# A change to a kernel

A Trainium2 kernel in Tile. Each change is traced through the code before it is run; then its result is given, and at the end why.

## The inputs

From the reference program:

~~~python
D_MODEL = 1024
BATCH = 1
SEQ = 1024
DEPTH = 1
CHUNK = 64
N_META = 16
Q_BLOCK = 128
EPS = 1e-6
NEG_INF = -1e30
ROPE_BASE = 10000.0
FOX_HEADS = 8
FOX_HEAD_DIM = D_MODEL // (2 * FOX_HEADS)
FOX_WIDTH = FOX_HEADS * FOX_HEAD_DIM
MLA_HEADS = 8
MLA_NOPE_DIM = 64
MLA_ROPE_DIM = 32
MLA_V_DIM = D_MODEL // (2 * MLA_HEADS)
MLA_Q_RANK = D_MODEL // 4
MLA_KV_RANK = D_MODEL // 8
MLA_QK_DIM = MLA_NOPE_DIM + MLA_ROPE_DIM
MLA_WIDTH = MLA_HEADS * MLA_V_DIM
D_MIX = FOX_WIDTH + MLA_WIDTH
IN_SPLITS = (FOX_WIDTH, FOX_WIDTH, FOX_WIDTH, FOX_HEADS, FOX_WIDTH,
             MLA_Q_RANK, MLA_KV_RANK, MLA_ROPE_DIM, MLA_WIDTH)
D_IN = sum(IN_SPLITS)
kernel_name = "hybrid_fox_mla_parallel_heads"
_drawn_inputs = setup_inputs
def setup_inputs(seed: int = 0) -> dict:
    key = jax.random.key(seed)
    ks = jax.random.split(key, 14)
    n = jax.random.normal
    f32 = jnp.float32
    return {
        "x": n(ks[0], (BATCH, SEQ, D_MODEL), f32),
        "meta": n(ks[1], (N_META, D_MODEL), f32),
        "norm_pre": 1.0 + 0.05 * n(ks[2], (DEPTH, D_MODEL), f32),
        "norm_post": 1.0 + 0.05 * n(ks[3], (DEPTH, D_MODEL), f32),
        "w_in": n(ks[4], (DEPTH, D_MODEL, D_IN), f32) * D_MODEL ** -0.5,
        "b_f": 2.0 + 0.5 * n(ks[5], (DEPTH, FOX_HEADS), f32),
        "q_norm": 1.0 + 0.05 * n(ks[6], (DEPTH, MLA_Q_RANK), f32),
        "w_uq": n(ks[7], (DEPTH, MLA_Q_RANK, MLA_HEADS * MLA_QK_DIM), f32) * MLA_Q_RANK ** -0.5,
        "kv_norm": 1.0 + 0.05 * n(ks[8], (DEPTH, MLA_KV_RANK), f32),
        "w_ukv": n(ks[9], (DEPTH, MLA_KV_RANK, MLA_HEADS * (MLA_NOPE_DIM + MLA_V_DIM)), f32) * MLA_KV_RANK ** -0.5,
        "w_out": n(ks[10], (DEPTH, D_MIX, D_MODEL), f32) * D_MIX ** -0.5,
    }
def setup_inputs(seed=0):
    import zlib
    import numpy as np
    out = dict(_drawn_inputs(seed))
    spreads = {}
    factors = {'q_norm': 5.054, 'kv_norm': 3.14}
    for name, (base, spread) in spreads.items():
        noise = np.random.default_rng([zlib.crc32(name.encode()), seed]).standard_normal(out[name].shape)
        drawn = base * np.exp(spread * noise) if base else spread * noise
        out[name] = __import__('jax').numpy.asarray(drawn.astype(out[name].dtype))
    for name, factor in factors.items():
        out[name] = (out[name] * factor).astype(out[name].dtype)
    return out
~~~

## The kernel

This version passes the check below. Parts that the changes do not touch are left out, as marked.

~~~python
# ... lines 1 to 5 stand in the diff
from concourse._compat import with_exitstack
from concourse.masks import make_identity
F32 = mybir.dt.float32
F32R = mybir.dt.float32r
BF16 = mybir.dt.bfloat16
F16 = mybir.dt.float16
I32 = mybir.dt.int32
AF = mybir.ActivationFunctionType
ALU = mybir.AluOpType
AX = mybir.AxisListType
PSUM = bass.MemoryType.PSUM
DRAM = bass.MemoryType.DRAM
P = 128
D = 1024
S = 1024
NM = 16
L = NM + S
NC = D // P
NT = S // P
H = 8
HD = 64
# ... lines 27 to 29 left out
CHUNKS = ((0, 346), (346, 346), (692, 348))
XA = NM + S // 2
XCHUNKS = ((0, 264), (264, 264), (XA, 512))
HALVES = ((0, 512), (512, 512))
COL_FQ, COL_FK, COL_FV, COL_F, COL_FG = 0, 512, 1024, 1536, 1544
COL_CQ, COL_CKV, COL_KR, COL_MG = 2056, 2312, 2440, 2472
@with_exitstack
def hybrid_kernel(ctx, tc, x, meta, norm_pre, norm_post, w_in, b_f, q_norm, w_uq, kv_norm, w_ukv, w_out,
                  rope_nat, rope_q, out):
    nc = tc.nc
    V, A, G, T, SY = nc.vector, nc.scalar, nc.gpsimd, nc.tensor, nc.sync
    def pool(name, bufs=1, space=None, side=None):
        kw = {}
        if space is not None:
            kw["space"] = space
        if side is not None:
# ... lines 46 to 63 left out
    G.memset(tri, 0.0)
    G.affine_select(tri, tri, pattern=[[-1, P]], compare_op=ALU.is_ge, fill=MASKED, base=0, channel_multiplier=1)
    blk = const.tile([P, 64], BF16, name="blk")
    G.memset(blk, 0.0)
    G.memset(blk[0:64, :], MASKED)
    zo = const.tile([P, 2], F32, name="zo")
    G.memset(zo, 0.0)
    G.memset(zo[64:65, 1:2], 1.0)
    G.memset(zo[96:97, 1:2], 1.0)
    def fill(eng, t, p0, p1, n, k):
        (A.copy if eng is A else eng.tensor_copy)(t[p0:p1, 0:n], zo[p0:p1, k : k + 1].to_broadcast([p1 - p0, n]))
# ... lines 75 to 77 left out
    G.memset(tiny, 1e-30)
    ones16 = const.tile([P, P], BF16, name="ones16")
    G.memset(ones16, 1.0)
# ... lines 81 to 95 left out
    fw, fw_st = pool("fw", bufs=2, side="right")
# ... lines 97 to 100 left out
    def xT(lo, c, c0, n):
        t, o = (((xAh, xAl), 0), ((xBh, xBl), XA))[c0 >= XA]
        return t[lo][:, c, c0 - o : c0 - o + n]
    def split(raw, hi, lo, hi_eng, lo_eng):
        if hi_eng is A:
            A.copy(hi, raw)
        else:
            hi_eng.tensor_copy(hi, raw)
        lo_eng.tensor_tensor(lo, raw, hi.bitcast(F32), ALU.subtract)
    def rsqrt_mean(pl, ss, n, tag):
        sd = pl.tile([P, n], F32, name="sd", tag=f"sd{tag}", bufs=2)
        A.activation(sd, ss, AF.Sqrt, bias=eps_t)
# ... lines 113 to 115 left out
        V.tensor_scalar(v, ss, EPS, -0.5, ALU.add, ALU.mult)
        V.tensor_tensor(v, v, r0, ALU.mult)
        V.tensor_tensor(v, v, r0, ALU.mult)
        r = pl.tile([P, n], F32, name="r", tag=f"r{tag}", bufs=2)
        V.scalar_tensor_tensor(r, v, 1.5, r0, ALU.add, ALU.mult)
# ... lines 121 to 143 left out
    def load_ukv(k, hi, lo, pl, tag):
        raw = pl.tile([P, 2, H, HD], F32, name="wkr", tag=tag, bufs=2)[:, 0]
        SY.dma_start(raw, wkv[:, k], allow_slow_non_contiguous=True)
        V.tensor_scalar(raw, raw, gkv, None, ALU.mult)
        split(raw, hi, lo, A, V)
        return raw
    xts = {}
    def load_x(t):
# ... lines 152 to 154 left out
            xt = fw.tile([P, D], F32, name=f"xt{t}", tag="wr", bufs=2)
        if t == 0:
            G.memset(xt[0:96, :], 0.0)
# ... lines 158 to 162 left out
    raws = deque()
    def load_w(k, cols):
        pl, tag = ((fw, "wr"), (xa, "wr2"))[k % 2]
        raw = pl.tile([P, 2, 512], F32, name="wraw", tag=tag, bufs=2)
        o = 0
        for c0, n in cols:
            SY.dma_start(raw[:, :, o : o + n], wv[:, 2 * (k % 4) : 2 * (k % 4) + 2, c0 : c0 + n],
                         allow_slow_non_contiguous=True)
            o += n
        raws.append(raw)
    def load_w1(k):
        load_w(k, ((COL_CQ, 416), (COL_F, 8)))
    def load_w2(k):
        load_w(k, ((COL_FV, 512),))
    def split_w1(k):
        raw = raws.popleft()
        split(raw[:, :, 0:W1], w1h[:, 2 * k : 2 * k + 2, :], w1l[:, 2 * k : 2 * k + 2, :], A, V)
    def split_w2(k):
        raw = raws.popleft()
        split(raw, w2h[:, 2 * k : 2 * k + 2, :], w2l[:, 2 * k : 2 * k + 2, :], V, G)
        for c in range(2 * k, 2 * k + 2):
            sq = xa.tile([P, 512], BF16, name="sq", tag="sq", bufs=2)
            A.activation(sq, raw[:, c - 2 * k, :], AF.Square, scale=gcol[:, c : c + 1])
            T.matmul(wsum, ones16, sq, start=c == 0, stop=c == NC - 1)
# ... lines 187 to 190 left out
    def natural_groups(pss, wh, wl, lo, n, c0=0, c1=NC):
        for c in range(c0, c1):
            for t, ps in pss:
                o = ps[:, lo : lo + n]
                T.matmul(o, xh(t, c), wh[:, c, lo : lo + n], start=c == 0, stop=False)
                T.matmul(o, xh(t, c), wl[:, c, lo : lo + n], start=False, stop=False)
                T.matmul(o, xl(t, c), wh[:, c, lo : lo + n], start=False, stop=c == NC - 1)
    def norm(t):
# ... lines 199 to 201 left out
        A.activation(junk, xt, AF.Square, scale=D**-0.5, accum_out=ss)
        r = rsqrt_mean(xs, ss, 1, "x")
        V.scalar_tensor_tensor(xt, xt, r, gB, ALU.mult, ALU.mult)
    def turn(t):
        xt = xts.pop(t)
        for g in range(2):
            pt = ps_t.tile([P, 4, P], F32, name="pt", tag="pt")
            for k in range(4):
                c = 4 * g + k
                T.transpose(pt[:, k, :], xt[:, c * P : (c + 1) * P], ident)
            sl = slice(4 * g, 4 * g + 4)
            if t == 0:
                split(pt, xTmh[:, sl, :], xTml[:, sl, :], A, V)
                split(pt[:, :, 112:128], xAh[:, sl, 0:NM], xAl[:, sl, 0:NM], A, V)
            else:
                split(pt, xT(0, sl, NM + (t - 1) * P, P), xT(1, sl, NM + (t - 1) * P, P), A, V)
    def split_v(src, scale, hi, lo):
        vs = xa.tile([P, H, HD], F32, name="vs", tag="vs", bufs=2)
        V.tensor_tensor(vs, src.rearrange("p (h d) -> p h d", d=HD), scale.rearrange("p (h d) -> p h d", d=HD), ALU.mult)
        A.copy(hi, vs)
        G.tensor_tensor(lo, vs, hi, ALU.subtract)
    def column_scales(ss, n, scale):
        b = xa.tile([P, 512], F32, name="bound", tag="vs", bufs=2)
        A.activation(b, ss, AF.Sqrt, scale=float(n), bias=tiny)
        bits = b.bitcast(I32)
        V.tensor_scalar(bits, bits, 0x7F800000, None, ALU.bitwise_and)
        V.tensor_scalar(bits, bits, -1.0, float(268 << 23), ALU.mult, ALU.add)
        V.tensor_copy(scale, b)
    def inverse_scales(scale, inv):
        pt = ps_t.tile([P, 4], F32, name="pinv", tag="pt")
        for k in range(4):
            T.matmul(pt[:, k : k + 1], scale[:, k * P : (k + 1) * P], ident16[:, 0:1], start=True, stop=True)
        V.tensor_scalar(inv.bitcast(I32), pt.bitcast(I32), -1.0, float(254 << 23), ALU.mult, ALU.add)
    def psa(name):
        return ps_a.tile([P, 512], F32, name=name, tag="psa")
    def latents(t):
        ps = psa("ps1")
        lo = 256 if t == 0 else 0
        natural_groups([(t, ps)], w1h, w1l, lo, W1 - lo)
        latents_out(t, ps)
    def latents_out(t, ps):
# ... lines 243 to 251 left out
        if t > 0:
            V.tensor_scalar(nt[:, 0:256], ps[:, 0:256], r[:, 0:1], 96.0**-0.5, ALU.mult, ALU.mult)
        V.tensor_scalar(nt[:, 256:384], ps[:, 256:384], r[:, 1:2], None, ALU.mult)
# ... lines 255 to 257 left out
        G.tensor_tensor(t1, kr[:, 0:32], rnat[:, t, 0:32], ALU.mult)
        t2 = xs.tile([P, 32], F32, name="t2", tag="t2", bufs=2)
        G.tensor_tensor(t2[:, 0:16], kr[:, 16:32], rnat[:, t, 32:48], ALU.mult)
        G.tensor_tensor(t2[:, 16:32], kr[:, 0:16], rnat[:, t, 48:64], ALU.mult)
        G.tensor_tensor(nt[:, 384:416], t1, t2, ALU.add)
        G.tensor_tensor(nt[:, 416:448], t1, t2, ALU.add)
        G.tensor_copy(fnat[:, t, :], kr[:, 32:40])
        nts[t] = nt
    nts, lts = {}, {}
    def latents_T(t):
        nt = nts.pop(t)
        b0 = 2 if t == 0 else 0
        pt = ps_t.tile([P, 4, P], F32, name="pl", tag="pt")
        for b, c0 in ((0, 0), (1, 128), (2, 256), (3, 320)):
            if b >= b0:
                T.transpose(pt[:, b, :], nt[:, c0 : c0 + P], ident)
        lat = xs.tile([P, 2, 4, P], F32R, name="lat", tag="lat", bufs=1)
        split(pt[:, b0:, :], lat[:, 0, b0:, :], lat[:, 1, b0:, :], A, V)
# ... lines 276 to 281 left out
    def latents_V(t):
        lh, ll = lts.pop(t)
        pv = ps_a.tile([P, 512], F32, name="pv", tag="psa")
        T.matmul(pv, lh, wv_h.rearrange("p h d -> p (h d)"), start=True, stop=False)
        T.matmul(pv, lh, wv_l.rearrange("p h d -> p (h d)"), start=False, stop=False)
        T.matmul(pv, ll, wv_h.rearrange("p h d -> p (h d)"), start=False, stop=True)
# ... lines 288 to 293 left out
        ps = psa("ps2")
# ... lines 295 to 347 left out
    T.matmul(usum, ones16, usq, start=True, stop=True)
# ... lines 349 to 354 left out
    order = [1, 2, 0] + list(range(3, NT + 1))
# ... lines 356 to 375 left out
    V.scalar_tensor_tensor(na, z, -1.0, z, ALU.mult, ALU.min)
# ... lines 377 to 382 left out
    V.scalar_tensor_tensor(ee, uu, 1.0, ee, ALU.subtract, ALU.subtract)
    V.reciprocal(uu, uu)
    V.tensor_tensor(ee, ee, uu, ALU.mult)
    V.tensor_tensor(lu, lu, ee, ALU.subtract)
    V.scalar_tensor_tensor(lu, z, 0.0, lu, ALU.min, ALU.subtract)
# ... lines 388 to 393 left out
    for g in range(3):
        pf = ps_t.tile([P, 4, P], F32, name="pf", tag="pt")
        tt = [t for t in range(4 * g, 4 * g + 4) if t <= NT]
        for k, t in enumerate(tt):
            T.transpose(pf[0:H, k, :], lu[:, t, :], ident)
        if g == 0:
            A.copy(zt[:, 0:NM], pf[0:H, 0, 112:128])
        k0 = 1 if g == 0 else 0
        n = len(tt) - k0
        c0 = NM + (tt[k0] - 1) * P
        A.copy(zt[:, c0 : c0 + n * P], pf[0:H, k0 : k0 + n, :])
    ncum = cu.tile([H, L], F32, name="ncum")
    ones = cu.tile([H, L], F32, name="ones")
    G.memset(ones, 1.0)
    V.tensor_tensor_scan(ncum, ones, zt, 0.0, ALU.mult, ALU.subtract)
    chi = cu.tile([H, L], F32R, name="chi")
    clo = cu.tile([H, L], F32R, name="clo")
    split(ncum, chi, clo, V, V)
    for k, src in enumerate((chi, clo)):
# ... lines 413 to 422 left out
    at, at_st = pool("at", side="left")
    ctx.enter_context(at_st)
    ps_g, ps_g_st = pool("ps_g", bufs=2, space=PSUM)
    ps_s, ps_s_st = pool("ps_s", bufs=2, space=PSUM)
    ps_1, ps_1_st = pool("ps_1", bufs=1, space=PSUM)
    ps_o, ps_o_st = pool("ps_o", bufs=1, space=PSUM)
    for st in (ps_g_st, ps_s_st, ps_1_st, ps_o_st):
        ctx.enter_context(st)
    NBLK = 2 * (NT + 1) + 2
    STEPS = ((7, 0), (6, 1), (5, 2), (4, 3))
    ST = [[stp.tile([P, L], F32R, name=f"st{b}{k}") for k in range(4)] for b in range(2)]
    jobs = deque()
    agenda = {}
    now = [0]
    evacs = deque()
# ... lines 438 to 451 stand in the diff
            if c is None:
                jobs.popleft()
                prepare()
            else:
                credit[0] -= c
    def evacuate():
        while evacs:
            evacs.popleft()()
    def evacuate_later(fn):
        evacuate()
        evacs.append(fn)
    avs = ps_o.tile([P, 2, 2, HD], F32, name="avs")
    LAG = 3
    NPH = 3
    phs = [at.tile([P, NBLK * P], F16, name=f"ph{k}", tag=f"ph{k}", bufs=1) for k in range(NPH)]
    for ph in phs:
        G.memset(ph, 0.0)
    def scores(i, passes, mask, mask_w, s1):
# ... lines 470 to 478 left out
        if i == NT - 1:
            s3 = s1[:, 384:512]
            pieces.append((s3, 912, P))
        for pi, (o, k0, w) in enumerate(pieces):
            last = pi == len(pieces) - 1
            for q, (sta, mov) in enumerate(passes):
                T.matmul(o, sta[:, i * P : (i + 1) * P], mov[:, k0 : k0 + w],
                         start=q == 0, stop=q == len(passes) - 1 and not last)
            if last:
                T.matmul(o[:, w - mask_w : w], ident16, mask, start=False, stop=True)
        return sf, s3
    def peaks(i, sf, s3):
        W = NM + P * (i + 1)
        nb = at.tile([P, 2], F32, name="nb", tag="nb", bufs=4)
        if s3 is None:
# ... lines 494 to 499 left out
    def exponentials(i, sf, s3, nb, pr, sums):
        W = NM + P * (i + 1)
        if s3 is None:
            A.activation(pr, sf[:, 112 : 112 + W], AF.Exp, bias=nb[:, 0:1], accum_out=sums[:, i : i + 1])
        else:
            A.activation(pr[:, 0:912], sf[:, 112:1024], AF.Exp, bias=nb[:, 0:1], accum_out=sums[:, i : i + 1])
            A.activation(pr[:, 912:L], s3, AF.Exp, bias=nb[:, 0:1], accum_out=sums[:, NT : NT + 1])
    def high(i, pr, ph):
        W = NM + P * (i + 1)
        A.activation(ph[:, 112 : 112 + W], pr, AF.Copy, scale=PSCALE)
    def low(i, pr, ph):
        n = i + 1
        W = NM + P * n
        V.scalar_tensor_tensor(ph[:, P + P * n : P + 2 * P * n], pr[:, NM:W], PSCALE, ph[:, P : P + P * n],
                               ALU.mult, ALU.subtract)
        V.scalar_tensor_tensor(ph[:, 96:112], pr[:, 0:NM], PSCALE, ph[:, 112:128], ALU.mult, ALU.subtract)
    def weighted(av, i, pT, vh):
        n = i + 1
        avf = av.rearrange("p t d -> p (t d)")
        for j in range(n + 1):
            p0 = 96 if j == 0 else 0
            T.matmul(avf, pT[p0:P, j, :], Vt[p0:P, j, vh].rearrange("p t d -> p (t d)"), start=j == 0, stop=False)
        for j in range(1, n + 1):
            T.matmul(avf[:, 0:HD], pT[:, n + j, :], Vt[:, j, vh, 0], start=False, stop=j == n)
    def head_end(onat, hh, sums):
        V.tensor_tensor(sums[:, NT - 1 : NT], sums[:, NT - 1 : NT], sums[:, NT : NT + 1], ALU.add)
        rs = at.tile([P, NT], F32, name="rs", tag="rs", bufs=2)
        V.reciprocal(rs, sums[:, 0:NT])
        V.tensor_scalar(rs, rs, 0.5 / PSCALE, None, ALU.mult)
        o = onat[:, :, hh * HD : (hh + 1) * HD]
        G.tensor_tensor(o, o, rs.unsqueeze(2).to_broadcast([P, NT, HD]), ALU.mult)
    extras = {}
    gates = {}
    def pair_end(onat, inv, pr_i, dst=None):
        def half(z):
            ps = ps_g.tile([P, 512], F32, name="pso", tag="g")
            for k in range(4):
                T.transpose(ps[:, k * P : (k + 1) * P], onat[:, 4 * z + k, :], ident)
            og = at.tile([P, 512], F32, name="og", tag="og", bufs=2)
            V.scalar_tensor_tensor(og, ps, inv, gates[pr_i, z], ALU.mult, ALU.mult)
            if dst is None:
                SY.dma_start(og_d[pr_i][:, z * 512 : (z + 1) * 512], og)
# ... lines 542 to 548 stand in the diff
            fn()
    steps = {}
    def step(first):
        now[0] += 1
        n = now[0]
        if first is not None:
            (ia, ib), passes, mask, mask_w, sums = first[0:5]
            s1 = ps_1.tile([P, 512], F32, name="s1", tag="s1") if ib < 3 else None
            sc = [scores(i, passes, mask, mask_w, s1) for i in (ia, ib)]
            nbs = [peaks(i, *x) for i, x in zip((ia, ib), sc)]
            wa, wb = NM + P * (ia + 1), NM + P * (ib + 1)
            pr = at.tile([P, wa + wb], F32, name="pr", tag="pr", bufs=2)
            prs = pr[:, 0:wa], pr[:, wa : wa + wb]
            for i, x, nb, p in zip((ia, ib), sc, nbs, prs):
                exponentials(i, *x, nb, p, sums)
            b0 = (1 + 2 * (ia + 1)) * P
            ph = phs[n % NPH]
            steps[n] = dict(t=(ia, ib), pr=prs, ph=ph, phs=(ph, ph[:, b0:]), b0=b0 // P, rest=first[5:])
        evacuate()
        prev = steps.get(n - 1)
        if prev is not None:
            for i, p, h in zip(prev["t"], prev["pr"], prev["phs"]):
                low(i, p, h)
            prev["pT"] = at.tile([P, NBLK, P], F16, name="pT", tag="pT", bufs=3)
            SY.dma_start_transpose(prev["pT"], prev["ph"])
        if first is not None:
            for i, p, h in zip((ia, ib), prs, steps[n]["phs"]):
                high(i, p, h)
        for fn in agenda.pop(n, ()):
            fn()
        old = steps.pop(n - LAG, None)
        if old is not None:
            (ia, ib), o, pT = old["t"], old["b0"], old["pT"]
            vh, onat, hh, after = old["rest"]
            weighted(avs[:, 1], ia, pT[:, 0:o, :], vh)
            weighted(avs[:, 0], ib, pT[:, o:, :], vh)
            V.tensor_reduce(onat[:, ib : ia + 1 : ia - ib, hh * HD : (hh + 1) * HD], avs.rearrange("p i t d -> p i d t"),
                            AX.X, ALU.add)
            if after is not None:
                after()
    def run_head(head, vh, hh, passes, mask, mask_w, onat, after):
        sums = at.tile([P, NT + 1], F32, name="sums", tag="sums", bufs=2)
        def end():
            head_end(onat, hh, sums)
            if after is not None:
                after()
        total = sum(j[1] for j in jobs if j[0] == head)
        for k, tiles in enumerate(STEPS):
            step((tiles, passes, mask, mask_w, sums, vh, onat, hh, end if k == len(STEPS) - 1 else None))
            work(head, 0.6 * total / len(STEPS))
            extra()
            work(head, 0.4 * total / len(STEPS))
        credit[0] = 1e9
        work(head, 0.0)
        credit[0] = 0.0
        evacuate()
        assert not jobs or jobs[0][0] > head
    wvw = w_in[0].rearrange("(c p) n -> p c n", p=P)
    def load_w(segs, w):
        def load():
            raw = fw.tile([P, NC, P], F32, name="wr", tag="wr", bufs=2)
            o = 0
            for c0, n in segs:
                SY.dma_start(raw[:, :, o : o + n], wvw[:, :, c0 : c0 + n], allow_slow_non_contiguous=True)
                o += n
            w.append(raw)
        def parts():
            hi = fw.tile([P, NC, P], F32R, name="wh", tag="wh")
# ... lines 617 to 623 stand in the diff
            T.matmul(ps[:, 0:n], hi[:, c, :], xT(0, c, c0, n), start=c == 0, stop=False)
            T.matmul(ps[:, 0:n], hi[:, c, :], xT(1, c, c0, n), start=False, stop=False)
            T.matmul(ps[:, 0:n], lo[:, c, :], xT(0, c, c0, n), start=False, stop=c == NC - 1)
            if c in (1, 3, 5):
                yield n / 400.0
    lp, lp_st = pool("lp", side="left")
    ck = [lp.tile([P, L], F32R, name=f"ck{k}") for k in range(2)]
    rq_t = lp.tile([P, S], F32, name="rq_t")
    wk_h = lp.tile([P, H, HD], F32R, name="wk_h")
    wk_l = lp.tile([P, H, HD], F32R, name="wk_l")
    def load_latent(dst, k, b, p0=0):
        SY.dma_start(dst.bitcast(F32), lat_d[k, b, p0:P, L - dst.shape[1] :])
# ... lines 636 to 639 left out
    def fox_proj(h):
        QS, KS, Q2, K2 = ST[h % 2]
        w = []
        def gen():
            for k in range(2):
                SY.dma_start(K2[64 + 32 * k : 65 + 32 * k, :].bitcast(F32), cum_d[k][h : h + 1, :])
            for c0, n in XCHUNKS:
                ps = ps_g.tile([P, 512], F32, name="psq", tag="g")
                yield from chan_group(ps, w, c0, n)
                q0 = max(c0, NM)
                qs = slice(q0 - NM, c0 + n - NM)
                pq = ps[0:64, q0 - c0 : n]
                pk = ps[64:128, 0:n]
                ks = slice(c0, c0 + n)
                A.activation(QS[0:64, qs], pq, AF.Copy, scale=0.125)
                A.activation(Q2[0:64, qs], pq, AF.Copy, scale=0.125)
                A.copy(KS[0:64, ks], pk)
                A.copy(KS[64:128, ks], pk)
                def evac(pq=pq, pk=pk, qs=qs, ks=ks):
                    V.scalar_tensor_tensor(QS[64:128, qs], pq, 0.125, QS[0:64, qs].bitcast(F32), ALU.mult, ALU.subtract)
                    V.tensor_tensor(K2[0:64, ks], pk, KS[0:64, ks].bitcast(F32), ALU.subtract)
                evacuate_later(evac)
# ... lines 662 to 674 stand in the diff
                yield from chan_group(ps, w, NM + 512 * z, 512)
                e = at.tile([P, 512], F32, name="ge", tag="ge", bufs=1)
# ... lines 677 to 683 stand in the diff
                        V.scalar_tensor_tensor(e, e, 1.0, ps, ALU.add, ALU.mult)
                        SY.dma_start(mg_d[p4][:, 512 * z : 512 * z + 512], e)
                evacuate_later(evac)
                yield 1.3
        return 5.15 * len(zs), gen(), prep
    GATES = ((("f", 0, (0, 1)),), (("m", 0, (0,)), ("m", 1, (0,))), (("f", 1, (0, 1)),), (("m", 2, (0,)), ("m", 3, (0,))),
             (("f", 2, (0, 1)),), (("m", 0, (1,)),), (("f", 3, (0, 1)),))
    def fox_jobs(h):
        add_job(h, *fox_proj(h + 1))
        for g in GATES[h]:
# ... lines 694 to 719 stand in the diff
        SY.dma_start(wkr[0], wkv[:, 0], allow_slow_non_contiguous=True)
        SY.dma_start(rq_t, rope_q)
# ... lines 722 to 728 stand in the diff
                for k in range(2):
                    later(1 + k, lambda k=k: load_latent(ck[k], k, 2))
                later(3, load_wk)
                later(4, split_wk)
            if hh == 0:
                onat = at.tile([P, NT, P], F32, name="onat", tag="onat", bufs=2)
            if h < H - 2:
# ... lines 736 to 742 stand in the diff
        xat_st.close()
        mp, mp_st = pool("mp", side="right")
        cqh = mp.tile([P, 2, S], F32R, name="cqh")
        cql = mp.tile([P, 2, S], F32R, name="cql")
        KS3 = [(ST[0][2], ST[0][3]), (mp.tile([P, L], F32R, name="kh2"), mp.tile([P, L], F32R, name="kl2")),
               (ST[1][2], ST[1][3])]
        KSET = (0, 1, 2, 0, 1, 2, 1, 0)
        def load_values(t0, t1):
            for t in range(t0, t1):
                SY.dma_start(Vt[:, t, 0:H], vm_d[t])
        wqv = w_uq[0].rearrange("(c p) (h e) -> p c h e", p=P, e=96)
        def mla_q(h):
            QH, QL = ST[h % 2][0:2]
            w = []
            def load():
                raw = mp.tile([P, 2, P], F32, name="wqr", tag="wqr", bufs=1)
                SY.dma_start(raw[:, :, 0:96], wqv[:, :, h, :], allow_slow_non_contiguous=True)
                SY.dma_start(raw[:, :, 96:112], wqv[:, :, h, 80:96], allow_slow_non_contiguous=True)
                SY.dma_start(raw[:, :, 112:128], wqv[:, :, h, 64:80], allow_slow_non_contiguous=True)
                w.append(raw)
            def parts():
                raw = w[0]
                hi = mp.tile([P, 2, P], F32R, name="wqh", tag="wqh", bufs=2)
                lo = mp.tile([P, 2, P], F32R, name="wql", tag="wql", bufs=2)
                for c in range(2):
# ... lines 768 to 788 stand in the diff
            SY.dma_start(raw, wo_v[:, c, :].rearrange("p (z n) -> p z n", z=2))
            def fn():
                hi, lo = (t[:, 2 * (c % 4) : 2 * (c % 4) + 2, :] for t in hl)
                split(raw, hi, lo, A, G)
# ... lines 793 to 799 stand in the diff
                SY.dma_start(raw[:, 0:n, :], og_d[c0 : c0 + n, :, t * P : (t + 1) * P].rearrange("c p k -> p c k"))
                ogs[t]["raw"] = raw
            def parts():
                raw = ogs[t]["raw"]
                hi = fw.tile([P, NC, P], F32R, name="ogh", tag="wh", bufs=2)
# ... lines 805 to 811 stand in the diff
                T.matmul(ps, hi, wh, start=c == first, stop=False)
# ... lines 813 to 818 stand in the diff
        def early_out(t, z):
            def gen():
                ps = ps_g.tile([P, 512], F32, name="psy", tag="g")
                out_group(ps, ogs[t], z, 0, NE, 0, NE - 1)
                if t >= 6:
                    if z == 0:
                        late[t] = fin.tile([P, D], F32, name=f"late{t}")
                    A.copy(late[t][:, z * 512 : (z + 1) * 512], ps)
                else:
                    ys = at.tile([P, 512], F32, name="ys", tag="ys", bufs=1)
# ... lines 829 to 835 stand in the diff
        def load_cq(c):
            for k in range(2):
                load_latent((cqh, cql)[k][:, c, :], k, c)
        for c in range(2):
            later(1, lambda c=c: load_cq(c))
        for s in range(2):
# ... lines 842 to 850 stand in the diff
        load_rope(2)
        ojobs = deque((t, z) for t in range(NT) for z in range(2))
        NJOBS = (0, 1, 2, 2, 2, 2, 3, 4)
        og7 = ST[0][0], ST[0][1]
        for h in range(H):
            p4, hh = divmod(h, 2)
            if hh == 0:
                onat = at.tile([P, NT, P], F32, name="onatm", tag="onat", bufs=2)
# ... lines 859 to 867 stand in the diff
            if h == H - 1:
                lp_st.close()
                mp_st.close()
                fin, fin_st = pool("fin", side="right")
                ctx.enter_context(fin_st)
                wo2 = fin.tile([P, NC, 512], F32R, name="wo2h"), fin.tile([P, NC, 512], F32R, name="wo2l")
                for c in range(4, 8):
# ... lines 875 to 886 stand in the diff
            run_head(H + h, h, hh, ((QH, KH), (QL, KH), (QH, KL)), blk, 64, onat, last)
    tl, tl_st = pool("tl", side="left")
    ctx.enter_context(tl_st)
# ... lines 890 to 897 stand in the diff
        return pl.tile([P, w], F32, name=name, tag=tag, bufs=bufs)[:, 0:D]
    def load_rows(t):
        if t < 6:
            y1 = row("y1")
            SY.dma_start(y1, y_d[t])
        else:
            y1 = late[t]
        xr = row("xr")
# ... lines 906 to 913 stand in the diff
        else:
            ps = ps_s.tile([P, 2, 512], F32, name="psf", tag="s2")
            pss[t] = ps[:, 0, :], ps[:, 1, :], ps.rearrange("p a b -> p (a b)")
    def products(t, c0, c1):
        for z in range(2):
            out_group(pss[t][z], ogs[t], z, max(c0, NE), c1, NE, 7)
    def final(t, last):
        y1, xr = rows.pop(t)
        nh = 2 if last else 1
        w = D // nh
        ss = tl.tile([P, 2], F32, name="ssm", tag="ssm", bufs=2)
        for k in range(nh):
            sl = slice(k * w, (k + 1) * w)
            V.tensor_tensor(y1[:, sl], pss[t][k if last else 2], y1[:, sl], ALU.add)
            junk = at.tile([P, D], BF16, name="junkm", tag="ge", bufs=1)
# ... lines 929 to 931 left out
        r = rsqrt_mean(tl, ss[:, 0:1], 1, "y")
        for k in range(nh):
            sl = slice(k * w, (k + 1) * w)
            V.scalar_tensor_tensor(y1[:, sl], y1[:, sl], r, gpost[:, sl], ALU.mult, ALU.mult)
            (V if last else G).tensor_tensor(y1[:, sl], y1[:, sl], xr[:, sl], ALU.add)
            SY.dma_start(out[0, t * P : (t + 1) * P, sl], y1[:, sl])
    A.activation(warm, eps_t, AF.Sqrt)
    pss = {}
    order = (0, 1, 6, 7, 2, 3, 4, 5)
    for t in order[:2]:
        load_late(t)
    for t in order[:5]:
        load_rows(t)
    step(None)
# ... lines 946 to 951 stand in the diff
    for k, t in enumerate(order):
        products(t, 7 if k < 2 else 0, 8)
        final(t, t == order[-1])
        if k + 2 < NT:
            load_late(order[k + 2])
        if k + 5 < NT:
            load_rows(order[k + 5])
_INS = ['x', 'meta', 'norm_pre', 'norm_post', 'w_in', 'b_f', 'q_norm', 'w_uq', 'kv_norm', 'w_ukv', 'w_out']
def _rope_tables():
    import numpy as np
    pos = np.arange(L, dtype=np.float32)
    inv = (10000.0 ** (-np.arange(0, 32, 2, dtype=np.float64) / 32.0)).astype(np.float32)
# ... lines 964 to 966 left out
    first = np.zeros((P, 64), np.float32)
    first[96:112] = nat[:NM]
    first[112:128] = nat[:NM]
    nat = np.concatenate([first[None], nat[NM:].reshape(NT, P, 64)], axis=0)
    ct, st = c[NM:].T, s[NM:].T
    q = np.concatenate([np.ones((64, S), np.float32), ct, ct, -st, st], axis=0)
    return np.ascontiguousarray(nat), np.ascontiguousarray(q)
def kernel(**inputs):
    import numpy as _np
    import concourse.bacc as _bacc
    from concourse.bass_utils import run_bass_kernel_spmd as _run
# ... lines 978 to 980 left out
    for name, a in [(n, inputs[n]) for n in _INS] + [("rope_nat", nat), ("rope_q", q)]:
        a = _np.ascontiguousarray(a)
        arrays[f"in_{name}"] = a
        args.append(nc.dram_tensor(f"in_{name}", a.shape, mybir.dt.from_np(a.dtype), kind="ExternalInput").ap())
    o = nc.dram_tensor("out_0", (1, S, D), F32, kind="ExternalOutput").ap()
# ... lines 986 to 989 left out
~~~

## The check

Each version is built for the chip and then run in the instruction-level simulator with its race detector on. The run must end, and the outputs must be finite and agree with the reference within bounds. A version can fail by a data race, a semaphore race, a deadlock, NaN or inf, wrong values, a read of memory that it has not written, or a refusal by the build. The simulator fills memory that was never written with NaN and refuses most reads of bytes that still belong to an earlier tile. Tile gives a tile its slot at its first write; tiles of one tag take their slots in the order in which the code first writes them, while other ready work may be reordered; a deadlock over slots is found when the kernel is built. The race detector takes semaphore waits and drains, with what follows from them, as order. Queue order serves between TensorE's matmuls and transposes, except in the row-tile case below; on another engine it does not order a compute instruction's write after an earlier compute instruction's read, whatever the distance. It also counts as data races, when nothing orders them, two engines on one PSUM bank and 32-partition quadrant, reads included; two matmuls from different row tiles of one tiling mode into one bank and quadrant; and two Pool instructions in which different Q7 cores both read or both write the same 16 partitions, the cores being counted from each operand's start partition. A wait on an engine's compute instruction covers its earlier compute instructions. Most reads of SBUF or PSUM bytes last written under another tensor's name are refused, padding included.

## Change 1, to the kernel above

~~~diff
--- before.py
+++ after.py
@@ -1,5 +1,6 @@
 from collections import deque
 from contextlib import ExitStack
+from itertools import zip_longest
 import concourse.bass as bass
 import concourse.tile as tile
 from concourse import mybir
@@ -438,14 +439,30 @@
     credit = [0.0]
     def later(n, fn):
         agenda.setdefault(now[0] + n, []).append(fn)
-    def add_job(head, cost, gen, prep=()):
-        jobs.append([head, cost, gen, list(prep)])
+    class Operands:
+        def __init__(self, kind, load, parts, first=0):
+            self.kind, self.load, self.parts, self.first, self.loaded = kind, load, parts, first, None
+    def add_job(head, cost, gen, operands=None):
+        jobs.append((head, cost, gen, operands))
     def prepare():
-        for k, j in enumerate(list(jobs)[:3]):
-            while j[3] and (k < 2 or len(j[3]) == 2):
-                j[3].pop(0)()
+        seen = {}
+        for j in list(jobs)[:10]:
+            o = j[3]
+            if o is None:
+                continue
+            s = seen.setdefault(o.kind, [])
+            if o not in s:
+                s.append(o)
+            k = s.index(o)
+            if k < 3 - (o.kind == "q") and o.loaded is None and (now[0] >= o.first or k == 0):
+                o.load()
+                o.loaded = now[0]
+            if k < 2 and o.loaded is not None and o.parts and (now[0] > o.loaded or j is jobs[0]):
+                o.parts()
+                o.parts = None
     def work(head, amount):
         credit[0] += amount
+        prepare()
         while jobs and jobs[0][0] <= head and credit[0] > 0.0:
             prepare()
             c = next(jobs[0][2], None)
@@ -542,7 +559,7 @@
             else:
                 split(og, dst[0][:, z * 512 : (z + 1) * 512], dst[1][:, z * 512 : (z + 1) * 512], A, V)
         for z in range(2):
-            extras[now[0] + z] = lambda z=z: half(z)
+            extras[now[0] + 1 + z] = lambda z=z: half(z)
     def extra():
         fn = extras.pop(now[0], None)
         if fn is not None:
@@ -617,7 +634,7 @@
             lo = fw.tile([P, NC, P], F32R, name="wl", tag="wl")
             split(w[0], hi, lo, A, G)
             w[:] = hi, lo
-        return load, parts
+        return Operands("w", load, parts)
     def chan_group(ps, w, c0, n):
         hi, lo = w
         for c in range(NC):
@@ -662,13 +679,9 @@
                 yield n / 400.0
         return 10.4, gen(), load_w(((COL_FQ + h * HD, HD), (COL_FK + h * HD, HD)), w)
     onat = None
-    gw = {}
     def gate_job(kind, p4, zs):
-        if (kind, p4) not in gw or kind == "m":
-            gw[kind, p4] = w = []
-            prep = load_w((((COL_FG, COL_MG)[kind == "m"] + p4 * P, P),), w)
-        else:
-            w, prep = gw[kind, p4], ()
+        w = []
+        prep = load_w((((COL_FG, COL_MG)[kind == "m"] + p4 * P, P),), w)
         def gen():
             for z in zs:
                 ps = ps_g.tile([P, 512], F32, name="psg", tag="g")
@@ -677,7 +690,7 @@
                 A.activation(e, ps, AF.Tanh, scale=0.5)
                 if kind == "f":
                     def evac(e=e, ps=ps, z=z):
-                        gates[p4, z] = g = at.tile([P, 512], F32, name="gate", tag="gate", bufs=2)
+                        gates[p4, z] = g = at.tile([P, 512], F32, name="gate", tag="gate", bufs=3)
                         V.scalar_tensor_tensor(g, e, 1.0, ps, ALU.add, ALU.mult)
                 else:
                     def evac(e=e, ps=ps, z=z):
@@ -694,26 +707,28 @@
             add_job(h, *gate_job(*g))
     add_job(-1, *fox_proj(0))
     fox_jobs(0)
-    credit[0] = 1e9
-    work(-1, 0.0)
+    work(-1, 3.0)
+    now[0] += 1
+    work(-1, 1e9)
     credit[0] = 0.0
     evacuate()
     def mla_k(pair):
-        def gen():
-            for c0, n in CHUNKS:
-                ps = ps_g.tile([P, 512], F32, name="psk", tag="g")
-                hi = wk_h[:, 2 * pair : 2 * pair + 2, :].rearrange("p h d -> p (h d)")
-                lo = wk_l[:, 2 * pair : 2 * pair + 2, :].rearrange("p h d -> p (h d)")
-                T.matmul(ps[:, 0:n], hi, ck[0][:, c0 : c0 + n], start=True, stop=False)
-                T.matmul(ps[:, 0:n], hi, ck[1][:, c0 : c0 + n], start=False, stop=False)
-                T.matmul(ps[:, 0:n], lo, ck[0][:, c0 : c0 + n], start=False, stop=True)
-                def evac(ps=ps, c0=c0, n=n):
-                    for b in range(2):
-                        kh, kl = KS3[KSET[2 * pair + b]]
-                        split(ps[64 * b : 64 * b + 64, 0:n], kh[0:64, c0 : c0 + n], kl[0:64, c0 : c0 + n], A, V)
-                evacuate_later(evac)
-                yield 1.0
-        return 3.0, gen(), ()
+        def gen(c0, n):
+            ps = ps_g.tile([P, 512], F32, name="psk", tag="g")
+            hi = wk_h[:, 2 * pair : 2 * pair + 2, :].rearrange("p h d -> p (h d)")
+            lo = wk_l[:, 2 * pair : 2 * pair + 2, :].rearrange("p h d -> p (h d)")
+            T.matmul(ps[:, 0:n], hi, ck[0][:, c0 : c0 + n], start=True, stop=False)
+            T.matmul(ps[:, 0:n], hi, ck[1][:, c0 : c0 + n], start=False, stop=False)
+            T.matmul(ps[:, 0:n], lo, ck[0][:, c0 : c0 + n], start=False, stop=True)
+            dst = [[t[0:64, c0 : c0 + n] for t in KS3[KSET[2 * pair + b]]] for b in range(2)]
+            for b in range(2):
+                A.copy(dst[b][0], ps[64 * b : 64 * b + 64, 0:n])
+            def evac():
+                for b in range(2):
+                    V.tensor_tensor(dst[b][1], ps[64 * b : 64 * b + 64, 0:n], dst[b][0].bitcast(F32), ALU.subtract)
+            evacuate_later(evac)
+            yield 0.8
+        return [(0.8, gen(c0, n), None) for c0, n in CHUNKS]
     wkr = []
     def load_wk():
         wkr.append(at.tile([P, 512], F32, name="wkr", tag="og", bufs=2).rearrange("p (h d) -> p h d", d=HD))
@@ -722,7 +737,7 @@
     def split_wk():
         V.tensor_scalar(wkr[0], wkr[0], gkv, None, ALU.mult)
         split(wkr[0], wk_h, wk_l, A, V)
-    with tc.manual_schedule(engines={mybir.EngineType.PE}):
+    with tc.manual_schedule(engines={mybir.EngineType.PE, mybir.EngineType.Activation, mybir.EngineType.DVE}):
         for h in range(H - 1):
             pr_i, hh = divmod(h, 2)
             if h == H - 3:
@@ -736,7 +751,8 @@
                 fox_jobs(h + 1)
             else:
                 add_job(H - 1, *gate_job("m", 1, (1,)))
-                add_job(H - 1, *mla_k(0))
+                k0 = mla_k(0)
+                add_job(H - 1, *k0[0])
             QS, KS, Q2, K2 = ST[h % 2]
             run_head(h, h + 1, hh, ((QS, KS), (Q2, K2)), tri, P, onat,
                      (lambda o=onat, p=pr_i: pair_end(o, inv_f[:, p : p + 1], p)) if hh else None)
@@ -768,21 +784,21 @@
                     G.tensor_scalar(raw[:, c, :], raw[:, c, :], gq[:, c : c + 1], None, ALU.mult)
                 split(raw, hi, lo, G, G)
                 w[:] = hi, lo
-            def gen():
+            def gen(c0, n):
                 hi, lo = w
-                for c0, n in HALVES:
-                    ps = ps_g.tile([P, 512], F32, name="psq", tag="g")
-                    for c in range(2):
-                        T.matmul(ps, hi[:, c, :], cqh[:, c, c0 : c0 + n], start=c == 0, stop=False)
-                        T.matmul(ps, hi[:, c, :], cql[:, c, c0 : c0 + n], start=False, stop=False)
-                        T.matmul(ps, lo[:, c, :], cqh[:, c, c0 : c0 + n], start=False, stop=c == 1)
-                    def evac(ps=ps, c0=c0, n=n):
-                        qt = mp.tile([P, 512], F32, name="qt", tag="qt", bufs=1)
-                        V.tensor_tensor(qt, ps, rq_t[:, c0 : c0 + n], ALU.mult)
-                        split(qt, QH[:, c0 : c0 + n], QL[:, c0 : c0 + n], A, G)
-                    evacuate_later(evac)
-                    yield 1.3
-            return 2.6, gen(), (load, parts)
+                ps = ps_g.tile([P, 512], F32, name="psq", tag="g")
+                for c in range(2):
+                    T.matmul(ps, hi[:, c, :], cqh[:, c, c0 : c0 + n], start=c == 0, stop=False)
+                    T.matmul(ps, hi[:, c, :], cql[:, c, c0 : c0 + n], start=False, stop=False)
+                    T.matmul(ps, lo[:, c, :], cqh[:, c, c0 : c0 + n], start=False, stop=c == 1)
+                def evac():
+                    qt = mp.tile([P, 512], F32, name="qt", tag="qt", bufs=1)
+                    V.tensor_tensor(qt, ps, rq_t[:, c0 : c0 + n], ALU.mult)
+                    split(qt, QH[:, c0 : c0 + n], QL[:, c0 : c0 + n], A, G)
+                evacuate_later(evac)
+                yield 1.3
+            o = Operands("q", load, parts)
+            return [(1.3, gen(c0, n), o) for c0, n in HALVES]
         wo_v = w_out[0].rearrange("(c p) n -> p c n", p=P)
         def load_wo(c, hl):
             raw = fw.tile([P, 2, 512], F32, name="wor", tag="wr", bufs=2)
@@ -793,7 +809,7 @@
                 for z in range(2):
                     wos[c, z] = hi[:, z, :], lo[:, z, :]
             later(1, fn)
-        def load_og(t, c0, n):
+        def load_og(t, c0, n, first=0):
             ogs[t] = {}
             def load():
                 raw = fw.tile([P, NC, P], F32, name="ogr", tag="wr", bufs=2)
@@ -805,7 +821,7 @@
                 lo = fw.tile([P, NC, P], F32R, name="ogl", tag="wl", bufs=2)
                 split(raw[:, 0:n, :], hi[:, 0:n, :], lo[:, 0:n, :], A, G)
                 ogs[t].update({c0 + c: (hi[:, c, :], lo[:, c, :]) for c in range(n)})
-            return load, parts
+            return Operands("w", load, parts, first)
         def out_group(ps, og, z, c0, c1, first, last):
             for c in range(c0, c1):
                 (hi, lo), (wh, wl) = og[c], wos[c, z]
@@ -813,6 +829,7 @@
                 T.matmul(ps, hi, wl, start=False, stop=False)
                 T.matmul(ps, lo, wh, start=False, stop=c == last)
         wos = {}
+        oo = {}
         ogs = {}
         late = {}
         NE = 4
@@ -829,7 +846,9 @@
                     A.copy(ys, ps)
                     SY.dma_start(y_d[t][:, z * 512 : (z + 1) * 512], ys)
                 yield 2.56
-            return 2.56, gen(), load_og(t, 0, NE) if z == 0 else ()
+            if z == 0:
+                oo[t] = load_og(t, 0, NE, 4 * H + 7)
+            return 2.56, gen(), oo[t]
         def load_rope(s):
             for k in range(2):
                 load_latent(KS3[s][k][64:P, :], k, 3, 64)
@@ -842,9 +861,10 @@
             later(2 + s, lambda s=s: load_rope(s))
         for k in range(3):
             later(4 + k, lambda k=k: load_values(3 * k, 3 * k + 3))
-        for j in (mla_q(0), gate_job("m", 2, (1,))):
+        q0, q1 = mla_q(0), mla_q(1)
+        for j in (q0[0], k0[1], q0[1], k0[2], gate_job("m", 2, (1,))):
             add_job(H - 1, *j)
-        for j in (gate_job("m", 3, (1,)), mla_q(1)):
+        for j in (gate_job("m", 3, (1,)), *q1):
             add_job(H, *j)
         QS, KS, Q2, K2 = ST[1]
         run_head(H - 1, H, 1, ((QS, KS), (Q2, K2)), tri, P, onat, lambda o=onat: pair_end(o, inv_f[:, 3:4], 3))
@@ -859,9 +879,9 @@
             else:
                 def load_gate(p4=p4):
                     for z in range(2):
-                        gates[4 + p4, z] = g = at.tile([P, 512], F32, name="gatem", tag="gate", bufs=2)
+                        gates[4 + p4, z] = g = at.tile([P, 512], F32, name="gatem", tag="gate", bufs=3)
                         SY.dma_start(g, mg_d[p4][:, z * 512 : (z + 1) * 512])
-                later(2, load_gate)
+                later(3, load_gate)
             if h == 0:
                 for c in range(4):
                     later(3 + c, lambda c=c: load_wo(c, (xBh, xBl)))
@@ -875,12 +895,15 @@
                     later(c // 2 - 1, lambda c=c: load_wo(c, wo2))
             g = h + 1
             if g < H:
-                if g < H - 1:
-                    add_job(H + g, *mla_q(g + 1))
-                if g % 2 == 1 and g < H - 1:
-                    add_job(H + g, *mla_k(g // 2 + 1))
-                for k in range(NJOBS[g]):
-                    add_job(H + g, *early_out(*ojobs.popleft()))
+                qs = mla_q(g + 1) if g < H - 1 else []
+                ks = mla_k(g // 2 + 1) if g % 2 == 1 and g < H - 1 else []
+                os = [early_out(*ojobs.popleft()) for _ in range(NJOBS[g])]
+                if g == 1:
+                    js = [qs[0], ks[0], qs[1], ks[1], ks[2]] + os
+                else:
+                    js = [j for group in zip_longest(qs, ks, os) for j in group if j is not None]
+                for j in js:
+                    add_job(H + g, *j)
             QH, QL = ST[h % 2][0:2]
             KH, KL = KS3[KSET[h]]
             last = (lambda o=onat, p=4 + p4: pair_end(o, inv_m[:, p - 4 : p - 3], p, og7 if p == 7 else None)) if hh else None
@@ -890,8 +913,8 @@
     gpost = fin.tile([P, D], F32, name="gpost")
     SY.dma_start(gpost, norm_post[0:1, :].to_broadcast([P, D]))
     rows = {}
-    slots = deque([(tl, "row", 2)] * 2 + [(at, "onat", 2)] + [(at, "pr", 2)] * 2
-                  + [(at, f"ph{k}", 1) for k in range(NPH)] + [(at, "pT", 3)] * 3 + [(at, "onat", 2)] + [(tl, "row", 2)] * 3)
+    slots = deque([(tl, "row", 1), (at, "onat", 2)] + [(at, "pr", 2)] * 2 + [(at, f"ph{k}", 1) for k in range(NPH)]
+                  + [(at, "pT", 3)] * 3 + [(at, "onat", 2), (tl, "row", 1)] + [(at, "pr", 2)] * 2)
     def row(name):
         pl, tag, bufs = slots.popleft()
         w = {"row": D, "onat": D, "pr": 2 * NM + 9 * P}.get(tag, NBLK * P // 2)
@@ -906,8 +929,9 @@
         SY.dma_start(xr, x[0, t * P : (t + 1) * P, :])
         rows[t] = y1, xr
     def load_late(t):
-        for fn in load_og(t, NE, 7 - NE):
-            fn()
+        o = load_og(t, NE, 7 - NE)
+        o.load()
+        o.parts()
         ogs[t][7] = og7[0][:, t * P : (t + 1) * P], og7[1][:, t * P : (t + 1) * P]
         if t == order[-1]:
             pss[t] = [ps_g.tile([P, 512], F32, name="psf", tag="g") for _ in range(2)]
@@ -946,6 +970,7 @@
     products(order[0], 0, 7)
     step(None)
     products(order[1], 0, 7)
+    step(None)
     for _ in range(2):
         step(None)
         extra()
~~~

### Trace

1. Hunks in order.
   - Imports: `zip_longest`.
   - `Operands` class; `add_job` now stores a tuple. `prepare()` ranks operands per kind ("w", "q") over the first ten jobs; `work` calls it at entry. Touches tags `wr`, `wh`, `wl`, `wqr`, `wqh`, `wql`.
   - `pair_end`: `extras[now[0] + z]` becomes `extras[now[0] + 1 + z]`. Touches the PSUM tag `g` and tag `og`.
   - `load_w` returns an `Operands`. `gate_job` has one `w` per job. Tag `gate` goes from bufs 2 to 3.
   - Prelude: `work(-1, 3.0)`, `now[0] += 1`, `work(-1, 1e9)`.
   - `mla_k` becomes three jobs, with its ACT copies issued at once and its subtracts deferred.
   - `manual_schedule` on PE becomes PE, Activation and DVE.
   - `mla_q` becomes two jobs sharing one operand; `load_og` and `early_out` likewise through `oo`.
   - Job orders change; `load_gate` moves to `later(3)`.
   - Tail: `slots` is rearranged, `load_late` calls `o.load(); o.parts()`, and one more `step(None)` is added.

2. `prepare()` at the first trip. Jobs are `fox_proj(0)` (head -1), `fox_proj(1)` and gate f0. All are kind "w" with indices 0, 1, 2. At now=0 all three satisfy `k < 3` and load. For index 0, `j is jobs[0]` holds, so its `parts` runs on the same visit and writes `hi, lo`. Two `wr` slots with three loads: the third raw is first written by a DMA queue and waits for the first raw's `split`, which is already emitted in that pass (k=0 load, k=0 parts, k=1 load, k=2 load). No later instruction is needed, so this closes.

3. Is `w` filled before `hi, lo = w`? `work` calls `prepare()` before `next(jobs[0][2])`; a front job's operand has k=0, so `(now[0] >= o.first or k == 0)` loads it and `j is jobs[0]` runs its parts. The second job of an `mla_q` pair shares the operand through `if o not in s`, and `o.parts` is then None. That order closes.

4. Step numbers. The prelude leaves now=1. Head h, tile step k therefore runs at now = 2 + 4h + k. Head 1's last step is 9; `steps.pop(n - LAG)` with LAG=3 returns it at n=12, which is head 2, k=2. There `end` calls `pair_end`, so `extras` receives keys 13 (head 2, k=3) and 14 (head 3, k=0). `extra()` runs after `work(head, 0.6 * total / len(STEPS))` in the same iteration.

5. What does `half` need? `ps_g.tile(... tag="g")` is a third user of a pool with `bufs=2`, shared with `psq` and `psg`. It issues PE transposes, then `V.scalar_tensor_tensor(og, ps, inv, gates[pr_i, z], ...)` on DVE. A group that has finished but whose `evac` is still in `evacs` holds one slot. A group suspended at a `chan_group` yield holds another. Could both be true when `half` runs?

6. Costs. `chan_group` yields `n / 400.0` at c = 1, 3, 5, and the caller yields a fourth time after `evacuate_later(evac)`. For `fox_proj` the chunks are 264, 264, 512: four of 0.66, four of 0.66, four of 1.28. A full gate group is 1.28, 1.28, 1.28, 1.3.

7. Key 13, head 2, k=3. Total is 10.4 + 10.3 = 20.7, so each step gives 3.105 then 2.07. Cumulative spend is 2.64, 5.28, 10.40, then 15.54 after the first gate group and 19.38 after three yields of the second. The budget at the end of k=2 is 15.525, so that step stops at 15.54 with the first gate's evac pending. `step` calls `evacuate()` at k=3 and emits it. The 0.6 budget there is 18.63, reached at 19.38: one partial `psg`, no pending evac. `half(0)` takes the free slot.

8. Gate slots at that point. Pair 0's two gates plus gate (1,0) fill bufs=3. Gate (1,1) is written by an evac emitted after `half(0)` has read gate (0,0). This is what bufs=3 provides.

9. Key 14, head 3, k=0. `run_head(2)` ended with `credit[0] = 0.0` and `evacuate()`. Head 3 has `fox_proj(4)` at 10.4 and `GATES[3]`, two m jobs of 5.15: total 20.7, 0.6 share 3.105. `step` evacuates first, with nothing left. Then `work` spends 0.66 four times: 2.64, and the fourth `next` runs c=6, 7, the four ACT copies and `evacuate_later(evac)`. Credit is 0.465, above zero, so the loop calls `next` once more: a new `psq` is taken for chunk 2 and its c=0, 1 matmuls are emitted. Credit becomes -0.195 and `work` returns.

10. State when `extra()` runs `half(1)`: slot one holds chunk 1's `psq`, whose deferred reads `V.scalar_tensor_tensor(QS[64:128, qs], pq, ...)` and `V.tensor_tensor(K2[0:64, ks], pk, ...)` are not emitted. Slot two holds chunk 2's `psq`, whose c=2 to 7 matmuls are not emitted. `pso` is the third tile. `extra()` has no `evacuate()`; its body is the `pop`, the test and `fn()`.

11. Does an order remain that lets it through? The transposes into `pso` need slot one, so they wait for chunk 1's deferred DVE reads. In code those reads come after `half(1)`'s four transposes and its DVE `og` product; they are emitted by the `evacuate_later` of chunk 2 or the next `step`. While only PE was manual, DVE could take the deferred reads ahead of the `og` product. Now `mybir.EngineType.DVE` is in the set, so if each listed engine keeps code order, DVE must issue the `og` product first. That product reads `pso`. Cycle: `og` product, transposes, slot one, deferred reads, `og` product. Slot two is no escape: chunk 2's remaining matmuls stand behind the transposes on PE.

12. Did the old timing meet it? The old keys were 12 and 13, and DVE was free, so no such cycle existed. The next pair's second half falls at 22, head 5, k=0: total 15.55, share 2.3325, stopping at 2.64 with only one slot held. Head 3 alone suffices.

13. Tag `ge` (bufs=1): a second gate's `A.activation(e, ...)` waits for the first's deferred DVE read, emitted just after it by `evacuate_later`. No DVE instruction between them depends on that activation, so this one does not bind.

14. `mla_k`: its ACT copies write `dst[b][0]` and the deferred subtract reads it through a bitcast, after the write in code. Tile tracks it. Tail row widths are not needed for the verdict.

15. Ranking. The cycle at now=14 is fixed by the credits and rests on no timing; it is met at the build, before any value is computed. The one assumption is that `manual_schedule` holds the listed engines to code order, which the name and the PE use suggest. No certain race or value fault was found. The forecast is a deadlock over the two `g` slots.

Verdict before the run: it deadlocks (chance of passing: 12 in 100).

### Result

The version deadlocked.

~~~text
DeadlockException: Deadlock detected!
Tile xr_6955 (needed by I-6956, InstDMACopy from kernel.py::929) is waiting for a slot of tag 'ph0' of pool 'at' (bufs=1); all of that tag's slots are held by ph0_1504.
Tile xr_6957 (needed by I-6958, InstDMACopy from kernel.py::929) is waiting for a slot of tag 'ph1' of pool 'at' (bufs=1); all of that tag's slots are held by ph1_1505.
Tile pso_2762 (needed by I-2763, InstMatmult from kernel.py::554) is waiting for a slot of tag 'g' of pool 'ps_g' (bufs=2); all of that tag's slots are held by psq_2726, psq_2755.
Tile wr_3012 (needed by I-3013, InstDMACopy from kernel.py::629) is waiting for a slot of tag 'wr' (without tag= or offset=, a tile's tag is its name) of pool 'fw' (bufs=2); all of that tag's slots are held by wr_2668, wr_2928.
If the tiles on a line above must be live at the same time, raise bufs= for their tag or give some of them another tag.
  line 1011, in kernel: with tile.TileContext(nc) as tc:
~~~

## Trying a fix

Steps 9 to 11 found it: `pso_2762` is `half(1)`'s tile, `psq_2726` the tile with deferred reads, `psq_2755` the half-built one. `extra` must evacuate first. Separately, `k == 0` overrides `first`: `early_out(0, 0)` loads `og_d` at 36, though `half` stores pair 3 at 37 and 38.

~~~diff
--- before.py
+++ after.py
@@ -455,5 +455,5 @@
                 s.append(o)
             k = s.index(o)
-            if k < 3 - (o.kind == "q") and o.loaded is None and (now[0] >= o.first or k == 0):
+            if k < 3 - (o.kind == "q") and o.loaded is None and (now[0] >= o.first or j is jobs[0]):
                 o.load()
                 o.loaded = now[0]
@@ -564,4 +564,5 @@
         fn = extras.pop(now[0], None)
         if fn is not None:
+            evacuate()
             fn()
     steps = {}
~~~

The deferred reads now precede the transposes, so `pso` takes their slot beside one partial group. The second edit holds the `og_d` load until 39; its job comes to the front only at 40, after the last `wos` split. At 39 a third `wr` tile waits for that split, which depends on nothing of it. Space in left-out lines, and another order fault among the three engines now kept in code order, remain the risks. Chance of passing: 75 in 100.

The patched version passed the check.

The run confirms that no deadlock is left; no chip ran the patched version. `evacuate()` cures the cycle and keeps the three engines in code order. It runs before every `half`, and what it gives up is the deferral at those calls. The `first` hunk was never tested alone, so the early `og_d` load is read from the code, not proven. The forecast names space in left-out lines as a risk without resting on it.

## Why change 1 failed

A tile that needs a slot waits for the last use of the tile that holds it. On an engine kept in code order, that use must not stand behind an instruction that needs the new tile. That `tc.manual_schedule` keeps this order is inferred from its name and from the result. Before the change DVE could take the deferred subtracts first, and the older timing kept `half(1)` out of head 3. No program is built, so nothing reaches a chip.

The second fault, in the code though never shown by a run, has its own rule. A read that stands in the code before the write it needs does not wait for that write. `first` is there to hold the load back, and only the job at the front has to be loaded regardless.

The trace in hindsight. Steps 9 to 11 decided it; 3.105, 2.64, 0.465 and -0.195 recount. One step is false: step 12, "The old keys were 12 and 13". The old prelude had no `now[0] += 1`, so pair 0's keys were 11 and 12; the places, head 2's last two steps, are as implied. Steps 11 and 15 guessed that `manual_schedule` keeps code order; both results fit. The trace did not weigh `or k == 0`, which overrides `first` for an operand that is first of its kind while its job is not at the front. The patched version closes both, and passed with the two hunks together.

To carry over. When an engine is added to a manual schedule, list for each new tile of a shared tag the uses of earlier tiles still deferred in a queue, and check that none of them stands on that engine behind an instruction that waits for the new tile. Recount which partial group is open at each moved call. Where a load has an earliest step, check every condition that overrides it against the step of the write it reads.
